# A change to a kernel

A Trainium2 kernel in Tile. Each change is traced through the code before it is run; then its result is given, and at the end why.

## The inputs

From the reference program:

~~~python
D_MODEL = 1024
BATCH = 1
SEQ = 128
DEPTH = 2
DEC_BATCH = 1
DEC_SEQ = 512
PAST_LEN = 128
GRID_W = 64
D_MIX = 1024
Q_BLK = 128
ROPE_BASE = 10000.0
NORM_EPS = 1e-6
NEG_INF = -1e30
F32 = jnp.float32
W_A = 256
H_A = 4
N_A = 64
LORA_W = 64
LORA_A = 64
GN_EPS = 64e-5
W_B = 256
H_B = 4
KV_B = 2
G_B = 2
HD_B = 64
WINDOW = 128
W_C = 256
NB_C = 4
BS_C = 64
CONV_W = 4
C_RG = 8.0
W_D = 256
H_D = 4
DQ_D = 32
HD_D = 64
PROJ_SIZES = (W_A, W_A, W_A, LORA_W, LORA_A, W_A,
              H_B * HD_B, KV_B * HD_B, KV_B * HD_B, W_B,
              W_C, W_C,
              H_D * 2 * DQ_D, H_D * 2 * DQ_D, H_D * HD_D, W_D)
P_TOTAL = 3456
kernel_name = 'hybrid_diffusion_prefix_step'
~~~

The reference program's inputs, by name, type and shape:

~~~text
x_prompt: float32 [1, 128, 1024]
x_sample: float32 [1, 512, 1024]
c: float32 [1, 1024]
cache_win_k: float32 [1, 2, 128, 2, 64]
cache_win_v: float32 [1, 2, 128, 2, 64]
cache_diff_k: float32 [1, 2, 128, 4, 2, 32]
cache_diff_v: float32 [1, 2, 128, 4, 64]
state_rwkv: float32 [1, 2, 2, 4, 64, 64]
state_lru: float32 [1, 2, 2, 256]
c_ctx: float32 [1024]
w_mod: float32 [2, 1024, 3072]
b_mod: float32 [2, 3072]
g_pre: float32 [2, 1024]
g_post: float32 [2, 1024]
w_in: float32 [2, 1024, 3456]
w_out: float32 [2, 1024, 1024]
rwkv_w0: float32 [2, 2, 256]
rwkv_w_up: float32 [2, 2, 64, 256]
rwkv_a0: float32 [2, 2, 256]
rwkv_a_up: float32 [2, 2, 64, 256]
rwkv_k_k: float32 [2, 256]
rwkv_k_a: float32 [2, 256]
rwkv_r_k: float32 [2, 4, 64]
rwkv_gn_g: float32 [2, 256]
rwkv_gn_b: float32 [2, 256]
win_sink: float32 [2, 4]
lru_conv_w: float32 [2, 4, 256]
lru_conv_b: float32 [2, 256]
lru_wa: float32 [2, 2, 4, 64, 64]
lru_ba: float32 [2, 2, 256]
lru_wx: float32 [2, 2, 4, 64, 64]
lru_bx: float32 [2, 2, 256]
lru_lambda: float32 [2, 2, 256]
diff_lambda: float32 [2, 4, 32]
diff_subln_g: float32 [2, 64]
~~~

## The kernel

This version passes the check below. Parts that the changes do not touch are left out, as marked.

~~~python
import itertools
import math
from contextlib import ExitStack, contextmanager
import numpy as np
import concourse.bass as bass
import concourse.tile as tile
from concourse import mybir
F32 = mybir.dt.float32
F32R = mybir.dt.float32r
I32 = mybir.dt.int32
AF = mybir.ActivationFunctionType
ALU = mybir.AluOpType
AX = mybir.AxisListType
PSUM = bass.MemoryType.PSUM
L = 2
D = 1024
T = 640
NT = 5
KC = 8
NCH = 10
EPS = 1e-6
C_ID = 0
C_AT = 128
C_WM = C_AT + 256
C_IND = C_WM + 256
C_SEL = C_IND + 2
# ... lines 27 to 30 left out
C_EYE = C_S32 + 128
NCONST = C_EYE + 64
_o = 0
PCOL = {}
# ... lines 35 to 39 left out
NPAR = _o
NPARK = PCOL["dl"]
DECAY = math.exp(-0.5)
U = 1280
SLOTS = {"HA": 4, "HB": 4, "WP": 3.2, "WQ": 3.2, "ZA": 4, "K": 4, "KPP": 0.2, "F": 10.2, "FA": 4}
N_RAW = 2
RAW = 1024
f = lambda *us: tuple(("F", u) for u in us)
fa = lambda *us: tuple(("FA", u) for u in us)
M_H = (("HA", 0), ("HB", 0))
M_WC = ((("WP", 0), ("WP", 1.6)), (("WQ", 0), ("WQ", 1.6)))
M_WV = fa(0, 1.6)
M_WF = ((("WP", 0), ("WP", 0.8)), (("WP", 1.6), ("WP", 2.4)))
M_SV, M_T1 = ("F", 0), f(9.2, 9.4, 9.6)
M_KF, M_RF, M_KK, M_WA = ("K", 0), ("K", 1), ("K", 2), ("K", 3)
M_TMO = 4
M_DQ = f(6, 5, 7)
M_ST = f(*(6 + 0.2 * k for k in range(10)))
M_RK, M_LORA, M_SEG = ("F", 8), ("F", 9.8), ("K", 3.5)
M_PT = (("ZA", 0), ("ZA", 0.5), ("ZA", 1), ("ZA", 1.5), ("ZA", 2), ("ZA", 2.5))
M_KR = (fa(0, 1), fa(2, 3))
M_AT = ("ZA", 0)
M_BKT = (fa(2, 3), (("K", 0), ("K", 1)))
M_BK = (f(6, 7), f(2, 3))
M_KT = (("F", 2), ("K", 2))
M_X, M_IT, M_Z = (("F", 3), ("WQ", 2)), ((("KPP", 0), ("F", 3.8)), (("KPP", 0), ("WQ", 2.8))), (("F", 3), ("WQ", 2))
M_N = M_NT = f(8, 8)
M_NS, M_Y = (("WQ", 0), ("WQ", 2)), ("WQ", 1)
M_S, M_FIN = (("K", 2.1), ("K", 0)), ("K", 0.8)
M_SQ, M_GN, M_BON = ("WQ", 2), ("K", 2.5), ("WQ", 0)
M_MIX = (("K", 3), None, ("F", 8.05), ("F", 3))
M_EW = f(6, 6.4, 6.8, 7.2)
M_PK, M_CK, M_CKH, M_KPP = ("F", 9.25), ("K", 1.02), ("F", 10), ("KPP", 0)
M_QP, M_KP = (("ZA", 0), ("ZA", 2)), (("ZA", 1), ("ZA", 3))
M_E, M_EP = fa(*(0.8 * k for k in range(5))), ("F", 9.05)
M_CX, M_CV, M_LW, M_LX = ("K", 1.02), ("K", 0), ("K", 2.1), ("K", 2.5)
M_LA, M_LU, M_LQ = f(0, 0.5), f(1, 1.5), f(2, 2.5)
M_WO = (("WQ", 0), ("WQ", 1.6)), (("WP", 0), ("WP", 1.6)), (("K", 0), ("K", 1.6)), (("ZA", 0), ("ZA", 1.6))
M_GP, M_PX, M_PY, M_HF = f(8, 3), f(5.6, 6.4, 7.2, 1), f(4, 4.8, 1.8), f(8.8, 9.2)
# ... lines 79 to 81 left out
HP = 1000
WP1 = 4000
DP1 = 1000
E_BANKS = (3, 6), (2,), (7,), (0, 1)
D_BANKS = (2, 3, 6, 7), (4,)
CUT = 24
F_WO = (8, 24)
DO_BANKS = (6, 7), (2, 3)
LRU_BANKS = (1, 0)
DP_BANKS = (4, 5, 6, 7)
F_BANKS = ((1, 0), (2, 3))
F_TILES = (4, 5, 6, 7, 0, 1)
F_AT = (0, 1, 8, 13, 18, 23)
F_LRU = (4, 8, 12, 16, 20, 23)
LRU_CONV = (1, 1)
LRU_Q = (1, 1, 1, 1)
LRU_U = (0, 1, 0, 1)
LRU_S = (0, 1, 0, 1)
LRU_H = (1, 1)
W_F = 3
OUT_BANKS = (0, 2)
W_O = (1, 1, 1, 1)
E_TILES = (2, 3, 13, 14)
TM_ORDER = (1, 0, 3, 4, 2)
OUT_LAG = 1
SM_BUFS = {"sm": 10, "smr": 8, "smw": 12, "smd": 4}
TM_ALSO = (0, 1, 2, 3)
HALF = (0, 256), (256, 640)
GATE = {0: (1, 0), 1: (1, 1), 2: (3, 0), 3: (3, 1), 6: (2, 0), 7: (2, 1), 13: (0, 0), 14: (0, 1)}
def _consts():
    c = np.zeros((128, NCONST), np.float32)
    c[:, C_ID:C_ID + 128] = np.eye(128, dtype=np.float32)
    s = (np.arange(128) % 64)[:, None]
    t = np.arange(64)[None]
# ... lines 116 to 126 left out
    for dim, co, so in ((64, C_C64, C_S64), (32, C_C32, C_S32)):
        q = dim // 4
        inv = (np.float32(10000.0) ** (-np.arange(0, dim // 2, 2, dtype=np.float32) / np.float32(dim // 2))).astype(np.float32)
        cs, sn = [], []
        for ps in pos:
            ang = ps[:, None] * inv[None]
            cs += [np.cos(ang), np.cos(ang)]
            sn += [-np.sin(ang), np.sin(ang)]
# ... lines 135 to 140 left out
def _perm_gk(n0):
    i = np.arange(256).reshape(2, 2, 64)
    return n0 + i.transpose(1, 0, 2).reshape(-1)
TMC = 6
FMT = 15
def _col_order():
    r = np.arange
    ar, ak, av, wa, ag, bq, bk, bg, cx, cg, dq, dk, dv, dg = (
        0, 256, 512, 768, 896, 1152, 1408, 1664, 1920, 2176, 2432, 2688, 2944, 3200)
    tm = np.concatenate([r(bk, bk + 256), _perm_gk(bq), r(dk, dk + 256), r(dv, dv + 256), r(dq, dq + 256), r(av, av + 256)])
    fm = np.concatenate([_perm_gk(bg), r(dg, dg + 256), r(cx, cx + 256), r(cg, cg + 256),
                         r(ak, ak + 256), r(wa, wa + 128), r(ar, ar + 256), r(ag, ag + 256)])
    return tm, fm
def prepare(inp):
    f = lambda n: np.asarray(inp[n], np.float32)
    o = {}
    o["consts"] = _consts()
# ... lines 158 to 162 left out
    def chunks(w, n):
        a = w.reshape(L, KC, 128, -1, n)
        return np.ascontiguousarray(a.transpose(0, 3, 2, 1, 4))
# ... lines 166 to 173 left out
    def put(n, a):
        par[:, :, PCOL[n]:PCOL[n] + a.shape[2]] = a
    fmv = lambda a: a.reshape(L, -1, 128).transpose(0, 2, 1)
    put("gpre", fmv(f("g_pre")))
    put("bmod", fmv(f("b_mod")))
# ... lines 179 to 190 left out
    put("sub", np.tile(f("diff_subln_g"), (1, 2))[:, :, None])
# ... lines 192 to 207 left out
    return o
OUTS = {"y": (T, D), "nwk": (L, 128, 128), "nwv": (L, 128, 128), "ndk": (L, 128, 256), "ndv": (L, 128, 256),
        "nsr": (L, 128, 4, 64), "nsl": (L, 128, 4)}
def finish(r):
    y = r["y"]
    sr = r["nsr"].reshape(L, 2, 64, 2, 2, 64).transpose(0, 3, 4, 1, 5, 2).reshape(1, L, 2, 4, 64, 64)
    sl = r["nsl"].reshape(L, 128, 2, 2).transpose(0, 2, 3, 1).reshape(1, L, 2, 256)
    c = np.ascontiguousarray
    return (c(y[512:])[None], c(y[:512])[None],
            r["nwk"].reshape(1, L, 128, 2, 64), r["nwv"].reshape(1, L, 128, 2, 64),
            r["ndk"].reshape(1, L, 128, 4, 2, 32), r["ndv"].reshape(1, L, 128, 4, 64), c(sr), c(sl))
class Net:
    def __init__(self, tc, es, I, O, dbg=None):
        self.tc, self.nc, self.I, self.O = tc, tc.nc, I, O
        self.dbg = dbg or {}
        nc = tc.nc
        self.V, self.A, self.G, self.P = nc.vector, nc.scalar, nc.gpsimd, nc.tensor
        self.pool = es.enter_context(tc.tile_pool(name="sb", bufs=1))
        self.ps = es.enter_context(tc.tile_pool(name="ps", bufs=1, space=PSUM))
        self.dram = es.enter_context(tc.tile_pool(name="dr", bufs=1, space=bass.MemoryType.DRAM))
        self.slots = {}
        self.banks = self.ps.tile([128, 8, 512], F32, name="banks")
        self.n = 0
        self.rot = {}
        self.sm_tag = "sm"
        self.w_engs = ("act", self.V), ("act", self.G), ("pool", self.V), ("pool", self.G)
        self.w_eng = self.w_engs[0]
        self.g_banks, self.t_banks = (0, 1), (4, 5)
    def sb(self, shape, tag, bufs=1, dt=F32):
        self.n += 1
        return self.pool.tile(list(shape), dt, tag=tag, bufs=bufs, name=f"{tag}_{self.n}")
    def new(self, *slots, dt=F32):
        for k in slots:
            self.n += 1
            self.slots[k] = dt, self.pool.tile([128, round(SLOTS[k] * U)], dt, tag=k, bufs=1, name=f"{k}_{self.n}")
    def at(self, place, shape, dt=F32):
        has, tile = self.slots[place[0]]
        o, n = round(place[1] * U), math.prod(shape[1:])
        assert o + n <= round(SLOTS[place[0]] * U), (place, shape)
        v = tile[0:shape[0], o:o + n]
        if dt != has:
            v = v.bitcast(dt)
        if len(shape) > 2:
            ax = "abcdef"[:len(shape) - 1]
            v = v.rearrange(f"p ({' '.join(ax)}) -> p {' '.join(ax)}", **dict(zip(ax, shape[1:])))
        return v
    def turn(self, key, places):
        k = self.rot.get(key, 0)
        self.rot[key] = k + 1
        return places[k % len(places)]
    def sm(self, shape, dt=F32):
        return self.sb(shape, self.sm_tag, SM_BUFS[self.sm_tag], dt)
    def psv(self, v, shape):
        v = v[0:shape[0], 0:math.prod(shape[1:])]
        if len(shape) > 2:
            ax = "abcdef"[:len(shape) - 1]
            v = v.rearrange(f"p ({' '.join(ax)}) -> p {' '.join(ax)}", **dict(zip(ax, shape[1:])))
        return v
    def bank(self, b, shape):
        return self.psv(self.banks[:, b, :], shape)
    def pair(self, b, shape=None):
        v = self.banks[:, b:b + 2, :]
        return v if shape is None else self.psv(v.rearrange("p a b -> p (a b)"), shape)
    def pg(self, shape):
        return self.bank(self.turn("g", self.g_banks), shape)
    def pt(self, shape):
        return self.bank(self.turn("t", self.t_banks), shape)
    def pu(self, shape):
        return self.bank(self.turn("u", self.u_banks), shape)
    def pr(self, shape):
        return self.bank(self.turn("r", self.r_banks), shape)
    def prp(self):
        return self.pair(self.turn("rp", self.r_pairs))
    def pp(self):
        return self.pair(self.turn("p", (4, 6)))
    def mm(self, out, lhsT, rhs, start=True, stop=True):
        self.P.matmul(out, lhsT, rhs, start=start, stop=stop)
    def dump(self, name, ap):
        if name in self.dbg:
            self.nc.sync.dma_start(self.dbg[name], ap)
    def rsqrt(self, out, x, scale, eps, E=None):
        V = E or self.V
        n = x.shape[-1]
        size = 10 if n <= 10 else 20
        t = self.sb([128, 3, size], f"rq{size}", 4 if n <= 10 else 2)
        w, y, q = (t[:, k, 0:n] for k in range(3))
        V.tensor_scalar(w, x, scale, eps, op0=ALU.mult, op1=ALU.add)
        V.tensor_scalar(y.bitcast(I32), w.bitcast(I32), -0.5, float(0x5F3759DF), op0=ALU.mult, op1=ALU.add)
        V.tensor_scalar(w, w, -0.5, None, op0=ALU.mult)
        for it in range(3):
            if E is not None:
                V.tensor_scalar(q, y, y, w, op0=ALU.mult, op1=ALU.mult)
            elif n == 1:
# ... lines 301 to 304 left out
            dst = out if it == 2 else y
            if E is not None:
                V.tensor_scalar(dst, q, 1.5, y, op0=ALU.add, op1=ALU.mult)
            else:
                V.scalar_tensor_tensor(dst, q, 1.5, y, op0=ALU.add, op1=ALU.mult)
        return out
    def setup(self):
        nc, I = self.nc, self.I
# ... lines 313 to 323 left out
        self.xd = self.dram.tile([T, D], F32, name="xd")
    def params(self, l):
        nc, I = self.nc, self.I
        p = self.sb([128, NPARK], "par", 2)
        nc.sync.dma_start(p, I["par"][l, :, 0:NPARK])
        return lambda n, j=0, w=1: p[:, PCOL[n] + j:PCOL[n] + j + w]
    def layer_weights(self, l):
        nc, I = self.nc, self.I
        self.lora = self.at(M_LORA, [128, 2, 256])
        nc.sync.dma_start(self.lora, I["lora"][l])
    def mod_chunk(self, l, c, start):
        ps = self.pg([128, 256])
        for h in range(2):
            if start:
                w = self.at(self.turn("mw", M_MW0), [128, 4, 256])
            else:
                w = self.raw()[:, 0:1024].rearrange("p (k n) -> p k n", n=256)
            self.nc.sync.dma_start(w, self.I["w_m"][l, c, :, 4 * h:4 * h + 4])
            for g in range(4):
# ... lines 343 to 346 left out
    def mod_columns(self, s):
        ps = self.pg([128, 2, 2])
        for j in range(2):
            self.mm(ps[:, j, :], s[:, 128 * j:128 * j + 128], self.c[:, C_SEL:C_SEL + 2])
        return ps
    def modulation(self, l, par, start=False):
        V = self.V
        gmul, gadd = self.mod[l]
        for k in range(KC):
            self.mark("modulation")
            ps = self.mod_columns(self.mod_chunk(l, k, start))
            V.tensor_scalar(gadd[:, k, :], ps[:, 0, :], par("bmod", k), None, op0=ALU.add)
            t = self.sb([128, 2], "smm", 2)
            V.tensor_scalar(t, ps[:, 1, :], par("bmod", 8 + k), 1.0, op0=ALU.add, op1=ALU.add)
            V.tensor_scalar(gmul[:, k, :], t, par("gpre", k), None, op0=ALU.mult)
            yield
    def gates(self, l, par):
        gg = self.gg
        for i in range(4):
            self.mark("modulation")
            ps = self.mod_columns(self.mod_chunk(l, KC + i, False))
            for j in range(2):
                k = 2 * i + j
                self.V.tensor_scalar(gg[:, k, :], ps[:, j, :], par("bmod", 16 + k), par("gpost", k), op0=ALU.add, op1=ALU.mult)
            yield
    def mod_tiles(self, l):
        self.mod[l] = self.sb([128, KC, 2], "gmul", 2), self.sb([128, KC, 2], "gadd", 2)
    def gate_rows(self):
        self.gp = [self.at(u, [128, 1024]) for u in M_GP]
        for st in range(2):
            for q in range(2):
                ps = self.bank(self.turn("mod", (6, 7)), [128, 512])
                for k in range(4):
                    self.mm(ps[:, 128 * k:128 * k + 128], self.gg[:, 4 * q + k, st:st + 1].to_broadcast([128, 128]), self.ident)
                self.A.activation(self.gp[st][:, 512 * q:512 * q + 512], ps, AF.Copy)
    def norm(self, x, xn, junk=None):
        ss = self.sb([128, 1], "s1", 6)
        self.A.activation(xn if junk is None else junk, x, AF.Square, accum_out=ss)
        r = self.sb([128, 1], "s1", 6)
        self.rsqrt(r, ss, 1.0 / D, EPS)
        self.V.tensor_scalar(xn, x, r, None, op0=ALU.mult)
    def start(self, par):
# ... lines 389 to 400 left out
        gmul, gadd = self.mod[0]
        for k, _ in enumerate(self.modulation(0, par, True)):
            self.mark("prenorm")
            h = self.at(self.turn("hf", M_HF0), [128, T])
            for st, tk in ((0, slice(0, 512)), (1, slice(512, T))):
                V.tensor_scalar(h[:, tk], xT[:, k, tk], gmul[:, k, st:st + 1], gadd[:, k, st:st + 1], op0=ALU.mult, op1=ALU.add)
            self.split(self.hhi[:, :, k, :], self.hlo[:, :, k, :], h.rearrange("p (i t) -> p i t", t=128), "act")
            yield
    def modulate(self, i, xn, mod, places):
        st = 0 if i < 4 else 1
        gmul, gadd = mod
        tk = slice(i * 128, (i + 1) * 128)
        for q in range(2):
            h = self.at(self.turn("hf", places), [128, 4, 128])
            ps = self.bank(self.turn("mod", (6, 7)), [128, 4, 128])
            for k in range(4):
                self.P.transpose(ps[:, k, :], xn[:, (4 * q + k) * 128:(4 * q + k + 1) * 128], self.ident)
            for k in range(4):
                kk = 4 * q + k
                self.A.activation(h[:, k, :], ps[:, k, :], AF.Identity,
                                  bias=gadd[:, kk, st:st + 1], scale=gmul[:, kk, st:st + 1])
            self.split(self.hhi[:, i, 4 * q:4 * q + 4, :], self.hlo[:, i, 4 * q:4 * q + 4, :], h)
    def split(self, hi, lo, x, eng=None, E=None):
        if eng == "act":
            self.A.activation(hi, x, AF.Copy)
        else:
            self.G.tensor_scalar(hi, x, 1.0, 0.0, op0=ALU.mult, op1=ALU.add)
        (E or self.V).tensor_tensor(lo, x, hi.bitcast(F32), op=ALU.subtract)
    def raw(self):
        self.n += 1
        return self.pool.tile([128, RAW], F32, tag="raw", bufs=N_RAW, name=f"raw_{self.n}")
    def weight(self, pieces, hi, lo):
        for src, sel in pieces:
            k, n = src.shape[1:]
            w = self.raw()[:, 0:k * n].rearrange("p (k n) -> p k n", n=n)
            self.nc.sync.dma_start(w, src)
            self.split(sel(hi), sel(lo), w, *self.w_eng)
        return hi, lo
    def w256(self, src, places=None):
        if places is None:
            places = self.turn("wc", M_WC)
            if self.slots["WQ"][0] != F32R:
                places = M_WC[0]
        if isinstance(src, list):
            n = 128 * len(src)
            pieces = [(a, lambda t, j=j: t[:, :, 128 * j:128 * j + 128]) for j, a in enumerate(src)]
        else:
            n = 256
            pieces = [(src[:, 4 * j:4 * j + 4, :], lambda t, j=j: t[:, 4 * j:4 * j + 4, :]) for j in range(2)]
        return self.weight(pieces, *(self.at(u, [128, KC, n], F32R) for u in places))
    def w128(self, src):
        return self.weight([(src, lambda t: t)], *(self.at(u, [128, KC, 128], F32R) for u in self.turn("wf", M_WF)))
    def gemm_tm(self, ps, ahi, alo, w, k0=0, n=KC, first=True, last=True):
        hi, lo = w
        for k in range(k0, len(ahi)):
            self.mm(ps, ahi[k], hi[k], start=first and k == 0, stop=False)
            self.mm(ps, ahi[k], lo[k], start=False, stop=False)
            self.mm(ps, alo[k], hi[k], start=False, stop=last and k == n - 1)
    def gemm_fm(self, ps, w, j, half, ks=range(KC)):
        hi, lo = w
        c = slice(128 * j, 128 * j + 128)
        t = slice(HALF[half][0] // 128, HALF[half][1] // 128)
        ps = ps.rearrange("p (i t) -> p i t", t=128)
        for k in ks:
            self.mm(ps, hi[:, k, c], self.hhi[:, t, k, :], start=k == 0, stop=False)
            self.mm(ps, hi[:, k, c], self.hlo[:, t, k, :], start=False, stop=False)
            self.mm(ps, lo[:, k, c], self.hhi[:, t, k, :], start=False, stop=k == KC - 1)
    def t1(self, shape):
        return self.at(self.turn("t1", M_T1), shape)
    def rope(self, E, dst, x, i, nh, dim, co, so):
        c = self.c
        cs = c[:, co + i * dim:co + (i + 1) * dim].unsqueeze(1).to_broadcast([128, nh, dim])
        sn = c[:, so + i * dim:so + (i + 1) * dim].rearrange("p (g t s) -> p g t s", g=2, t=2)
        t1 = dst.rearrange("p (h d) -> p h d", d=dim)
        t2 = self.t1([128, 2, nh, 2, dim // 4])
        E.tensor_tensor(t1, x.rearrange("p (h d) -> p h d", d=dim), cs, op=ALU.mult)
        xs = x.rearrange("p (h g t s) -> p t h g s", g=2, t=2, s=dim // 4)
        ds = dst.rearrange("p (h g t s) -> p t h g s", g=2, t=2, s=dim // 4)
        for t in range(2):
            E.tensor_tensor(t2[:, t], xs[:, 1 - t], sn[:, :, t, :].unsqueeze(1).to_broadcast([128, nh, 2, dim // 4]), op=ALU.mult)
            E.tensor_tensor(ds[:, t], ds[:, t], t2[:, t], op=ALU.add)
    def tm_alloc(self, l):
        I, nc = self.I, self.nc
        self.qT = self.at(("F", M_TMO), [128, 2, T])
        kb = self.at(("F", M_TMO + 1), [128, 2, T])
        self.kT = kb[:, 0, :]
        self.bv = kb[:, 1, :].rearrange("p (i n) -> p i n", i=NT)
        self.n += 1
        self.qkv = self.dram.tile([3, 128, NT, 256], F32, tag="qkv", bufs=2, name=f"qkv_{self.n}")
        self.SV = self.at(M_SV, [128, NT, 2, 4, 64])
        ctx = self.sb([128, 2, 128], "ctx")
        self.kTc, self.bvc = ctx[:, 0, :], ctx[:, 1, :]
        nc.sync.dma_start(self.kTc, I["cwk"][l])
        nc.sync.dma_start(self.bvc, I["cwv"][l])
    def tm_chunk(self, l, ch, also=iter(()), w=None):
        w = [[t[:, k, :] for k in range(KC)] for t in w or self.w256(self.I["w_tm"][l, ch])]
        later = None
        for i in (4, 0, 1, 2, 3):
            self.mark("tm_chunk")
            tk = slice(i * 128, i * 128 + 128)
            ps = self.pg([128, 256])
            self.gemm_tm(ps, [self.hhi[:, i, k, :] for k in range(KC)], [self.hlo[:, i, k, :] for k in range(KC)], w)
            if later:
                later()
            later = self.tm_evac(l, ch, i, ps)
            if i in TM_ALSO:
                next(also, None)
        if later:
            later()
    def tm_evac(self, l, ch, i, ps):
        A, nc, O = self.A, self.nc, self.O
        tk = slice(i * 128, i * 128 + 128)
        if ch == 0:
# ... lines 514 to 521 left out
            def rest():
                pt = self.pt([128, 128])
                self.P.transpose(pt, r, self.ident)
                A.activation(self.kT[:, i * 128:i * 128 + 128], pt, AF.Copy)
# ... lines 526 to 532 left out
            def rest():
                pt = self.pt([128, 2, 128])
                for g in range(2):
                    self.P.transpose(pt[:, g, :], r[:, 128 * g:128 * g + 128], self.ident)
                A.activation(self.qT[:, :, tk], pt, AF.Copy)
            return rest
        elif ch in (2, 4):
# ... lines 540 to 544 left out
            else:
                x = self.t1([128, 256])
                A.activation(x, ps, AF.Copy)
                self.rope(self.G, dst, x, i, 8, 32, C_C32, C_S32)
            nc.sync.dma_start(self.qkv[1 if ch == 2 else 0, :, i, :], dst)
        elif ch == 3:
            dst = self.at(self.turn("st", M_ST), [128, 256])
            A.activation(dst, ps, AF.Copy)
            nc.sync.dma_start(self.qkv[2, :, i, :], dst)
            if i == 4:
                nc.sync.dma_start(O["ndv"][l], dst)
# ... lines 556 to 559 left out
    def fm_start(self, l, ts, w, steps):
        ps = {(j, half): self.pr([128, t1 - t0]) for j in range(len(ts)) for half, (t0, t1) in enumerate(HALF)}
        for k, _ in enumerate(steps):
            self.mark("fm1")
            for (j, half), o in ps.items():
                self.gemm_fm(o, w, j, half, (k,))
        for (j, half), o in ps.items():
            self.fm_evac(l, ts[j], half, o)
    def fm(self, l, ts, w):
        for j, t in enumerate(ts):
            for half, (t0, t1) in enumerate(HALF):
                ps = self.pg([128, t1 - t0])
                self.gemm_fm(ps, w, j, half)
                self.fm_evac(l, t, half, ps)
    def fm_evac(self, l, t, half, ps):
        A, V = self.A, self.V
        s = slice(*HALF[half])
        if t in GATE and GATE[t][0] == 1:
            m = GATE[t][1]
            g = self.sb([128, 384], "mt")[:, 0:s.stop - s.start]
# ... lines 580 to 583 left out
        elif t in GATE:
            br, m = GATE[t]
            if m == 0 and half == 0:
                self.mix[br] = self.at(M_MIX[br], [128, 2, T])
            g = self.mix[br][:, m, s]
            A.activation(g, ps, AF.Tanh, scale=0.5)
            V.scalar_tensor_tensor(g, g, 1.0, ps, op0=ALU.add, op1=ALU.mult)
        elif t in (4, 5):
            if t == 4 and half == 0:
                self.cx = self.at(M_CX, [128, 2, 646])
                self.G.memset(self.cx, 0.0)
# ... lines 595 to 600 left out
        elif t in (8, 9):
            if t == 8 and half == 0:
                self.kf = self.at(M_KF, [128, 2, T])
            A.activation(self.kf[:, t - 8, s], ps, AF.Copy)
# ... lines 605 to 609 left out
        elif t in (11, 12):
            if t == 11 and half == 0:
                self.rf = self.at(M_RF, [128, 2, T])
            A.activation(self.rf[:, t - 11, s], ps, AF.Copy)
    def window_probs(self, i, g):
        V, A = self.V, self.A
        tk = slice(i * 128, i * 128 + 128)
        lo, hi = (4, 4) if i == 4 else (max(i - 1, 0), min(i + 1, 3))
        m = (hi - lo + 1) * 128
        n = m + (128 if i < 4 else 0)
# ... lines 620 to 632 left out
        nm = self.sm([128, 2])
        V.tensor_tensor(nm, mx, self.sink8[:, 2 * g:2 * g + 2], op=ALU.max)
        V.tensor_scalar(nm, nm, -0.125, None, op0=ALU.mult)
        s = self.sm([128, 2])
        e = []
        for kv in range(2):
            eh = self.at(self.turn("ew", M_EW), [128, 512])
            A.activation(eh[:, 0:n], ps[:, kv, 0:n], AF.Exp, bias=nm[:, kv:kv + 1], scale=0.125, accum_out=s[:, kv:kv + 1])
            e.append(eh)
        es = self.sm([128, 2])
        V.tensor_tensor(es, self.par("sink", 2 * g, 2), nm, op=ALU.add)
        A.activation(es, es, AF.Exp)
        return i, g, n, lo, hi, e, s, es
    def window_values(self, i, g, n, lo, hi, e, s, es):
        V, A, P = self.V, self.A, self.P
# ... lines 648 to 650 left out
        V.tensor_tensor(es, es, s, op=ALU.add)
# ... lines 652 to 670 left out
        last = None
# ... lines 672 to 682 left out
    def diff_lam(self, l, lam_init):
        V, A = self.V, self.A
# ... lines 685 to 697 left out
    def pd(self, shape):
        return self.bank(self.turn("dp", DP_BANKS), shape)
    def diff_pack(self, l, h):
        A, V, G, P = self.A, self.V, self.G, self.P
# ... lines 702 to 724 left out
        raw = self.at(M_CK, [96, 2, 128])
# ... lines 726 to 731 left out
    def diff_max(self, mx, k, qp, kp, kpp):
        V = self.V
# ... lines 734 to 749 left out
    def diff_shift(self, mx, qp):
        V, A, P = self.V, self.A, self.P
# ... lines 752 to 779 left out
    def diff_values(self, h, b, e, kp):
        V = self.V
        ps = self.pair(2)[:, :, 0:326]
        po = ps[:, :, 0:325].rearrange("p m (i e) -> p m i e", e=65)
        def ends(start):
            for m in range(2):
                self.mm(ps[:, m, :], self.zero[96:97, 0:1].to_broadcast([1, 128]), kp[96:97, 0, 0:326], start=start, stop=not start)
# ... lines 787 to 807 left out
        for _ in range(2):
# ... lines 809 to 814 left out
    def diff(self, l, lam_init):
        V, G, P = self.V, self.G, self.P
# ... lines 817 to 821 left out
        self.dvc = self.sb([128, 4, 65], "ctx")
        self.zero = self.sb([128, 1], "zero", 1, F32R)
# ... lines 824 to 830 left out
        order = (NT, 0, 1, 2, 3, 4)
        packs = nxt = None
        last = None
# ... lines 834 to 859 left out
    def diff_out(self, m):
        for j0, n in ((0, 4), (4, 1)):
            pt = self.bank(self.turn("do", DO_BANKS[m]), [128, n * 128])
            for j in range(n):
                self.P.transpose(pt[:, 128 * j:128 * j + 128], self.dy[:, j0 + j, 128 * m:128 * m + 128], self.ident)
            mx = self.mix[3][:, m, j0 * 128:(j0 + n) * 128]
            self.V.scalar_tensor_tensor(mx, pt, self.par("sub"), mx, op0=ALU.mult, op1=ALU.mult)
    def stt(self, pool, out, x, c, y, op0, op1, tmp=None):
        if not pool:
            self.V.scalar_tensor_tensor(out, x, c, y, op0=op0, op1=op1)
            return
        t = out if tmp is None else tmp
        if op0 == ALU.add:
            self.G.tensor_scalar(t, x, 1.0, c, op0=ALU.mult, op1=op0)
        else:
            self.G.tensor_scalar(t, x, c, 0.0, op0=op0, op1=ALU.add)
        self.G.tensor_tensor(out, t, y, op=op1)
    def lru(self, l):
        V, A, G = self.V, self.A, self.G
# ... lines 879 to 915 left out
        for m in range(2):
# ... lines 917 to 943 left out
            for d in range(2):
                j = 2 * d + m
                (G if LRU_S[j] else V).tensor_tensor(u[d], u[d], q[d], op=ALU.mult)
                for t0, n, init in ((0, 512, h0h[:, j:j + 1]), (512, 128, 0.0)):
                    sl = slice(t0, t0 + n)
                    rv = (lambda z: z[:, sl]) if d == 0 else (lambda z: z[:, sl][:, ::-1])
                    V.tensor_tensor_scan(rv(q[d]), rv(a[d]), rv(u[d]), init, op0=ALU.mult, op1=ALU.add)
                col = 639 if d == 0 else 512
                V.tensor_scalar(fin[:, j:j + 1], q[d][:, col:col + 1], 2.0, None, op0=ALU.mult)
            E = G if LRU_H[m] else V
# ... lines 954 to 959 left out
    def rwkv_norm(self):
        V, A, G, P = self.V, self.A, self.G, self.P
# ... lines 962 to 988 left out
    def rwkv_bonus(self, d):
        V = self.V
# ... lines 991 to 1001 left out
    def rwkv_pre(self, d):
        V, A, G = self.V, self.A, self.G
# ... lines 1004 to 1014 left out
        for m in range(2):
# ... lines 1016 to 1031 left out
            A.activation(pc, pc, AF.Exp, scale=-1.0)
            v3 = lambda z: z.rearrange("p (a b) -> p a b", b=64)
            eP, eN = v3(tw), v3(pc)
            V.tensor_copy(self.eC[:, d, m, :], eP[:, :, 63 if d == 0 else 0])
            kk, kf, rf = v3(self.kk[:, m, :]), self.kf[:, m, :], v3(self.rf[:, m, :])
            KR = self.KR[d, m] = self.at(M_KR[d][m], [128, NCH, 2, 64])
# ... lines 1038 to 1044 left out
            BK = self.bk[d, m] = self.at(M_BK[d][m], [128, NT, 4, 64])
            e4 = eN.rearrange("p (i a) b -> p i a b", a=2)
            v4 = lambda z: z.rearrange("p (i a b) -> p i a b", a=2, b=64)
            k = BK[:, :, 0:4:3, :]
            V.tensor_scalar(k, v4(ta), ka[:, m:m + 1], ka[:, 2 + m:3 + m], op0=ALU.mult, op1=ALU.add)
# ... lines 1050 to 1054 left out
    def rwkv_mats(self, d):
        V = self.V
        AT = self.AT[d] = self.at(M_AT, [128, 2, NT, 4, 128])
# ... lines 1058 to 1069 left out
    def rwkv_ends(self, d):
        A, G, P = self.A, self.G, self.P
        flat = {m: self.bk[d, m].rearrange("p i a b -> p (i a b)") for m in range(2)}
        for m in range(2):
# ... lines 1074 to 1076 left out
            for c0 in range(0, NCH, 4):
                n = min(4, NCH - c0)
                pt = self.pr([128, 4, 128])
                for c in range(c0, c0 + n):
                    P.transpose(pt[:, c - c0, :], flat[m][:, c * 128:c * 128 + 128], self.ident)
                A.activation(t[:, c0:c0 + n, :], pt[:, 0:n, :], AF.Copy)
    def rwkv_keys(self, d):
        A, P, AT, SV = self.A, self.P, self.AT[d], self.SV
        KT = self.KT = self.at(M_KT[d], [128, NT, 4, 64])
        for i in range(NT):
            kt = self.pr([64, 2, 2, 128])
            for p in range(2):
                for m in range(2):
                    P.transpose(kt[:, p, m, :], self.KR[d, m][:, 2 * i + p, 0, :], self.ident)
            for p in range(2):
                base = 64 * (1 - p)
                A.activation(KT[base:base + 64, i], kt[:, p].rearrange("p m (h e) -> p (m h) e", h=2), AF.Copy)
        for i0 in range(0, NT, 2):
            n = min(2, NT - i0)
            pa = self.pr([128, 2, 4, 64])
            for i in range(i0, i0 + n):
                for h in range(4):
                    for p in range(2):
                        base, nat = 64 * (1 - p), 64 * p
                        self.mm(pa[base:base + 64, i - i0, h, :], AT[nat:nat + 64, p, i, h, 0:64], SV[nat:nat + 64, i, p, h, :])
            for p in range(2):
                rw = slice(64 * (1 - p), 64 * (1 - p) + 64)
                A.activation(SV[rw, i0:i0 + n, p], pa[rw, 0:n], AF.Copy)
    def rwkv_inv(self, d):
        V, A, G, nc = self.V, self.A, self.G, self.nc
        AT = self.AT[d]
        self.n += 1
        xd, nd, ntd = (self.dram.tile([80, 32, 32], F32, tag=f"inv{k}", bufs=2, name=f"inv{k}_{self.n}") for k in range(3))
        quad = [(p, b, slice(20 * (2 * p + b), 20 * (2 * p + b) + 20), slice(64 * (1 - p) + 32 * b, 64 * (1 - p) + 32 * b + 32))
                for p in range(2) for b in range(2)]
        blk = lambda p, b, rw: AT[rw, p, :, :, 32 * b:32 * b + 32].rearrange("p i h t -> p (i h) t")
        for p, b, us, rw in quad:
            nc.sync.dma_start(xd[us].rearrange("u s t -> s u t"), blk(p, b, rw))
        X, N = self.at(M_X[d], [80, 32, 32]), self.at(M_N[d], [80, 32, 32])
        nc.sync.dma_start(X, xd)
        G.memset(N, 0.0)
        G.memset(N.rearrange("p s t -> p (s t)")[:, 0:1024:33], 1.0)
        for j in (range(31, 0, -1) if d == 0 else range(31)):
            rows, cols = (slice(0, j), slice(j, 32)) if d == 0 else (slice(j + 1, 32), slice(0, j + 1))
            nr = rows.stop - rows.start
            cut = CUT if d == 0 else 32 - CUT
            parts = [(slice(cols.start, min(cut, cols.stop)), d), (slice(max(cut, cols.start), cols.stop), 1 - d)]
            for cs, e in parts:
                n = cs.stop - cs.start
                if n > 0:
                    E = (G, V)[e]
                    t = self.at(M_IT[d][e], [80, nr, n])
                    E.tensor_tensor(t, X[:, rows, j:j + 1].to_broadcast([80, nr, n]),
                                    N[:, j:j + 1, cs].to_broadcast([80, nr, n]), op=ALU.mult)
                    E.tensor_tensor(N[:, rows, cs], N[:, rows, cs], t, op=ALU.subtract)
        V.tensor_copy(X, N.rearrange("p s t -> p t s"))
        nc.sync.dma_start(nd, N)
        nc.sync.dma_start(ntd, X)
        NT_ = self.at(M_NT[d], [128, 20, 32])
        for p, b, us, rw in quad:
            nc.sync.dma_start(blk(p, b, rw), nd[us].rearrange("u s t -> s u t"))
            if b == d:
                nc.sync.dma_start(NT_[rw], ntd[us].rearrange("u s t -> s u t"))
        ps = self.prp()[:, :, 0:320].rearrange("p a (u t) -> p a u t", t=32)
        z = self.at(M_Z[d], [128, 20, 32])
        co = 32 * (1 - d)
        rows = []
        for p in range(2):
            base = 64 * (1 - p)
            rows.append((slice(base + 32 * d, base + 32 * d + 32), slice(base + 32 * (1 - d), base + 32 * (1 - d) + 32)))
        for u in range(20):
            for p in range(2):
# ... lines 1149 to 1162 left out
    def step(self, d, c):
        return c if d == 0 else (7 - c if c < 8 else 17 - c)
    def rwkv_solve(self, d):
        V, A, G, P = self.V, self.A, self.G, self.P
        AT, KT, SV = self.AT[d], self.KT, self.SV
        NS = self.NS[d] = self.at(M_NS[d], [128, NCH, 2, 64])
# ... lines 1169 to 1172 left out
        for i0 in range(0, NT, 2):
            n = min(2, NT - i0)
            for i in range(i0, i0 + n):
                pw = self.pr([128, 4, 2, 64])
# ... lines 1177 to 1196 left out
            for m in range(2):
                KR = self.KR[d, m][:, 2 * i0:2 * i0 + 2 * n].rearrange("q (i p) a t -> q p i a t", p=2)
# ... lines 1199 to 1221 left out
    def rwkv_chain(self, l):
        V, A, G, nc = self.V, self.A, self.G, self.nc
        S = self.S = [self.at(u, [128, 8, 2, 64]) for u in M_S]
# ... lines 1225 to 1248 left out
    def rwkv_read(self, l):
        V = self.V
        for i0, n in ((0, 4), (4, 1)):
            ps = self.prp().rearrange("q a (i m t) -> q a i m t", i=4, m=2)
            for i in range(i0, i0 + n):
                for hp in range(2):
                    for m in range(2):
                        rw = slice(64 * hp, 64 * hp + 64)
                        for p in range(2):
                            c = 2 * i + p
                            o = ps[64 * p:64 * p + 64, hp, i - i0, m, :]
                            if i < 4:
                                self.mm(o, self.KR[0, m][rw, c, 1, :], self.S[0][rw, self.step(0, c), m, :], start=True, stop=False)
                                self.mm(o, self.KR[1, m][rw, c, 1, :], self.S[1][rw, self.step(1, c), m, :], start=False, stop=True)
                            else:
                                d = 1 - p
# ... lines 1265 to 1268 left out
    def rwkv_out(self, l):
# ... lines 1270 to 1294 left out
        E = V
# ... lines 1296 to 1303 left out
    def split_mix(self, b):
        hi, lo = (t[:, :, 2 * b:2 * b + 2, :].rearrange("p i k t -> p k i t") for t in (self.hhi, self.hlo))
        self.split(hi, lo, self.mix[b].rearrange("p k (i t) -> p k i t", t=128))
# ... lines 1307 to 1311 left out
        for _ in self.wo_steps:
# ... lines 1313 to 1323 left out
        def part(i, n, k0, k1, **flags):
            self.gemm_tm(ys[i][:, n // 2, 256 * (n % 2):256 * (n % 2) + 256],
                         *([t[:, i, k, :] for k in range(k1)] for t in (self.hhi, self.hlo)), self.wo[n], k0, KC, **flags)
        def ends(start):
            for a in range(2):
                self.mm(ys[0][:, a, :], self.zero[96:97, 0:1].to_broadcast([1, 128]),
                        self.hhi[96:97, 0, 0:4, :].rearrange("p k t -> p (k t)"), start=start, stop=not start)
# ... lines 1331 to 1347 left out
    def out_weights(self, l):
        self.wo = {}
        for n in range(4):
# ... lines 1351 to 1356 left out
            for h in range(2):
                self.mark("wo")
                self.w_eng = self.w_engs[self.turn("wo", W_O)]
                self.weight([(self.I["w_o"][l, n, :, 4 * h:4 * h + 4, :], lambda x: x[:, 4 * h:4 * h + 4, :])], *t)
            self.w_eng = eng
            yield
    def post(self, l, tiles, ys, xs):
        V, A, nc = self.V, self.A, self.nc
        n = len(tiles)
        ss = self.sb([128, n], "s1", 6)
        yo = {}
        for j, i in enumerate(tiles):
            xs[i] = self.at(self.turn("px", M_PX), [128, 1024])
            nc.sync.dma_start(xs[i], (self.I["x0"] if l == 0 else self.xd)[i * 128:(i + 1) * 128, :])
            ys[i] = ys[i].rearrange("p a b -> p (a b)")
            yo[i] = self.at(self.turn("py", M_PY), [128, 1024])
            A.activation(yo[i], ys[i], AF.Square, accum_out=ss[:, j:j + 1])
        r = self.sb([128, n], "s1", 6)
        self.rsqrt(r, ss, 1.0 / D, EPS)
        for j, i in enumerate(tiles):
            x = xs[i]
            V.scalar_tensor_tensor(yo[i], ys[i], r[:, j:j + 1], self.gp[0 if i < 4 else 1], op0=ALU.mult, op1=ALU.mult)
            self.G.tensor_tensor(x, x, yo[i], op=ALU.add)
            nc.sync.dma_start((self.xd if l + 1 < L else self.O["y"])[i * 128:(i + 1) * 128, :], x)
    def post_norm(self, tiles, xs, mod):
        n = len(tiles)
        ss = self.sb([128, n], "s1", 6)
        yo = {i: self.at(self.turn("py", M_PY), [128, 1024]) for i in tiles}
        for j, i in enumerate(tiles):
            self.A.activation(yo[i], xs[i], AF.Square, accum_out=ss[:, j:j + 1])
        r = self.sb([128, n], "s1", 6)
        self.rsqrt(r, ss, 1.0 / D, EPS)
        for j, i in enumerate(tiles):
            self.V.tensor_scalar(yo[i], xs[i], r[:, j:j + 1], None, op0=ALU.mult)
            self.modulate(i, yo[i], mod, M_HF)
    def mark(self, label):
        pass
    def run(self):
        self._l = 0
        self.mark("setup")
        self.setup()
        par = self.params(0)
        self.new("F", "FA", "ZA", "K")
        self.mod = {}
        self.mod_tiles(0)
        self.new("HA", "HB", "WP", "WQ", dt=F32R)
        self.hhi, self.hlo = (self.at(u, [128, NT, KC, 128], F32R) for u in M_H)
        for l in range(L):
            par = self.layer(l, par)
    def layer(self, l, par):
        lam_init = 0.8 - 0.6 * math.exp(-0.3 * l)
        I = self.I
        self._l = l
# ... lines 1410 to 1414 left out
        if l:
            self.new("ZA", "K")
            self.new("WQ", dt=F32R)
        self.new("KPP")
        self.layer_weights(l)
        self.tm_alloc(l)
# ... lines 1421 to 1423 left out
        if l + 1 < L:
            nxt = self.params(l + 1)
            self.mod_tiles(l + 1)
            mods.append(self.modulation(l + 1, nxt))
        mods = itertools.chain(*mods)
        if l:
            self.g_banks = (2, 3)
            self.tm_chunk(l, 5, w=self.wv)
            self.new("FA")
            self.g_banks = (0, 1)
        self.mark("fm1")
        for ts in ((8, 9), (10, 11), (12,)):
            self.mark("fm1")
            w = self.w256([I["w_fm"][l, t] for t in ts])
            if l == 0 and ts[0] == 8:
                self.fm_start(l, ts, w, self.start(par))
            else:
                self.fm(l, ts, w)
            if ts[0] == 8:
                with self.first():
                    self.mark("rwkv_norm")
                    self.rwkv_norm()
        if l == 0:
            self.tm_chunk(l, 5)
        with self.first():
            for name in ("pre", "bonus", "mats", "ends", "inv", "keys"):
                self.stage(name, 0)
        self.sm_tag = "sm"
        for n, ch in enumerate(TM_ORDER):
            if n == 2:
                self.new("WQ")
            self.tm_chunk(l, ch, mods)
        self.r_banks, self.r_pairs = D_BANKS
        with self.first():
            self.stage("solve", 0)
        self.r_banks, self.r_pairs, self.t_banks, self.g_banks = E_BANKS
        with self.first():
            for name in ("pre", "mats", "ends", "inv", "keys", "solve"):
                self.stage(name, 1)
        self.sm_tag = "smw"
# ... lines 1464 to 1469 left out
        for _ in win:
            pass
        self.r_banks, self.r_pairs = (2, 3), (2,)
        with self.first():
            self.mark("rwkv_chain")
            self.rwkv_chain(l)
# ... lines 1476 to 1480 left out
        self.sm_tag = "sm"
        self.new("ZA", "KPP", dt=F32R)
        self.w_eng = self.w_engs[W_F]
        tiles = iter(F_TILES)
        lru = self.lru(l)
        self.wo_steps = self.out_weights(l)
        for n, _ in enumerate(self.early(self.diff(l, lam_init), DP1)):
            for _ in range(F_AT.count(n)):
                t = next(tiles)
                self.mark("fm2")
                self.fm(l, (t,), self.w128(I["w_fm"][l, t]))
            for _ in range(F_LRU.count(n)):
                next(lru, None)
            for _ in range(F_WO.count(n)):
                next(self.wo_steps)
        for _ in itertools.chain(lru, mods):
            pass
        self.out(l, self.mod.get(l + 1))
        return nxt
    def early(self, steps, offset):
        while True:
            with self.tc.high_priority(offset=offset):
                try:
                    next(steps)
                except StopIteration:
                    return
            yield
    @contextmanager
    def first(self):
        tag, self.sm_tag = self.sm_tag, "smr"
        with self.tc.high_priority(offset=HP):
            yield
        self.sm_tag = tag
    def stage(self, name, d):
        self.mark(f"rwkv_{name}{d}_")
        getattr(self, "rwkv_" + name)(d)
def body(tc, I, O, dbg=None):
    with ExitStack() as es:
        Net(tc, es, I, O, dbg).run()
def context(nc):
    return tile.TileContext(nc, schedule_with_timeline_sim=True)
def kernel(**inputs):
    import concourse.bacc as bacc
    from concourse.bass_utils import run_bass_kernel_spmd
    nc = bacc.Bacc("TRN2", target_bir_lowering=False, num_devices=1)
    arrays = prepare(inputs)
    I = {n: nc.dram_tensor(f"in_{n}", a.shape, F32, kind="ExternalInput").ap() for n, a in arrays.items()}
    O = {n: nc.dram_tensor(f"out_{n}", s, F32, kind="ExternalOutput").ap() for n, s in OUTS.items()}
    with context(nc) as tc:
        body(tc, I, O)
    r = run_bass_kernel_spmd(nc, [{f"in_{n}": a for n, a in arrays.items()}], core_ids=[0])
    return finish({n: r.results[0][f"out_{n}"] for n in OUTS})
~~~

## The check

Each version is built for the chip and then run in the instruction-level simulator with its race detector on. The run must end, and the outputs must be finite and agree with the reference within bounds. A version can fail by a data race, a semaphore race, a deadlock, NaN or inf, wrong values, a read of memory that it has not written, or a refusal by the build. The simulator fills memory that was never written with NaN and refuses most reads of bytes that still belong to an earlier tile. Tile gives a tile its slot at its first write; tiles of one tag take their slots in the order in which the code first writes them, while other ready work may be reordered; a deadlock over slots is found when the kernel is built.

## Change 1, to the kernel above

~~~diff
--- before.py
+++ after.py
@@ -1,3 +1,4 @@
+import heapq
 import itertools
 import math
 from contextlib import ExitStack, contextmanager
@@ -1514,9 +1515,103 @@
     def stage(self, name, d):
         self.mark(f"rwkv_{name}{d}_")
         getattr(self, "rwkv_" + name)(d)
+ENGINES = "PE", "DVE", "Activation", "Pool", "SP"
+SEEN = {"PE": 0.2, "DVE": 0.1, "Activation": 0.12, "Pool": 0.1}
+NEXT = {"DVE": 0.06, "Activation": 0.06, "Pool": 0.06}
+def _width(a):
+    return math.prod(k for _, k in list(a.ap)[1:])
+def _engine(i):
+    return str(i.engine).split(".")[-1]
+def _length(i):
+    e, kind = _engine(i), type(i).__name__[4:]
+    aps = [a for a in (*i.outs, *i.ins) if hasattr(a, "ap")]
+    n = max(_width(a) for a in aps)
+    psum = any(a.memref.startswith("banks") for a in aps)
+    if e == "PE":
+        n, m, k = _width(i.ins[0]), _width(i.ins[1]), list(i.ins[0].ap)[0][1]
+        if i.ins[0].dtype == F32R and k > 64:
+            return max(m / 1200, n / 2300 + 0.008)
+        if k <= 64 and m <= 64:
+            return max(0.025, n / 2400) * (1 if k > 32 else 0.7)
+        return max(m / 1200 + 0.004, n / 1200 + 0.003) * (0.3 if m <= 32 else 0.6 if m <= 64 else 1)
+    if e == "Activation":
+        return 0.21 + 0.0008 * n
+    if e == "Pool":
+        return 0.24 + 0.00208 * n if kind == "TensorTensor" else 0.28 + 0.00083 * n if kind != "Memset" else 0.11 + 0.00082 * n
+    return (0.16 if psum else 0.3) + 0.00106 * n
+def _list_schedule(names, engine, length, deps, size):
+    succ, left = {n: [] for n in names}, {}
+    for n in names:
+        left[n] = len(deps[n])
+        for x in deps[n]:
+            succ[x].append(n)
+    seen = lambda n, s: 0.0 if engine[n] == engine[s] != "SP" else SEEN.get(engine[n], 0.0)
+    todo, tail, free = [n for n in names if not left[n]], {}, dict(left)
+    for n in todo:
+        for s in succ[n]:
+            free[s] -= 1
+            if not free[s]:
+                todo.append(s)
+    for n in reversed(todo):
+        own = length[n] + (2.0 + size[n] / 220 if engine[n] == "SP" else 0.0)
+        tail[n] = own + max((tail[s] + seen(n, s) for s in succ[n]), default=0.0)
+    rank = {n: (-tail[n], k) for k, n in enumerate(names)}
+    idle, link, ready = dict.fromkeys(ENGINES, 0.0), 0.0, dict.fromkeys(names, 0.0)
+    come, here, out = {e: [] for e in ENGINES}, {e: [] for e in ENGINES}, []
+    for n in names:
+        if not left[n]:
+            heapq.heappush(come[engine[n]], (0.0, rank[n], n))
+    while len(out) < len(names):
+        t, e = min((idle[e] if here[e] else max(idle[e], come[e][0][0]), e) for e in ENGINES if here[e] or come[e])
+        while come[e] and come[e][0][0] <= t:
+            _, r, n = heapq.heappop(come[e])
+            heapq.heappush(here[e], (r, n))
+        _, n = heapq.heappop(here[e])
+        out.append(n)
+        end = t + length[n]
+        idle[e] = end + NEXT.get(e, 0.0)
+        if e == "SP":
+            link = max(link, t + 1.2) + size[n] / 220
+            end = link + 0.6
+        for s in succ[n]:
+            ready[s] = max(ready[s], end + seen(n, s))
+            left[s] -= 1
+            if not left[s]:
+                heapq.heappush(come[engine[s]], (ready[s], rank[s], s))
+    return out
+def plan(I, O):
+    import concourse.bacc as bacc
+    nc = bacc.Bacc("TRN2", target_bir_lowering=False, num_devices=1)
+    I, O = ({n: nc.dram_tensor(f"{p}_{n}", a.shape, F32, kind=k).ap() for n, a in x.items()}
+            for p, x, k in (("in", I, "ExternalInput"), ("out", O, "ExternalOutput")))
+    with tile.TileContext(nc, schedule_with_timeline_sim=True) as tc:
+        with ExitStack() as es:
+            Net(tc, es, I, O).run()
+        trace = list(nc.cur_bb.bb.instructions)
+    names = [i.name for i in trace if _engine(i) in ENGINES and i.outs and hasattr(i.outs[0], "ap")]
+    place = {i.name: k for k, i in enumerate(trace)}
+    known = set(names)
+    trace = {i.name: i for i in trace}
+    engine = {n: _engine(trace[n]) for n in names}
+    length = {n: 0.08 if engine[n] == "SP" else _length(trace[n]) for n in names}
+    size = {n: math.prod(k for _, k in trace[n].outs[0].ap) / 256 if engine[n] == "SP" else 0.0 for n in names}
+    deps = {n: {d for d, _ in nc.dependency_edges(n)} & known for n in names}
+    return [place[n] for n in _list_schedule(names, engine, length, deps, size)]
+def follow(tc, order):
+    trace = list(tc.nc.cur_bb.bb.instructions)
+    last = {}
+    for k in order:
+        i = trace[k]
+        e = _engine(i)
+        if e in last:
+            tc.add_manual_dep(i, last[e].name, mybir.DependencyInfo(mybir.DependencyClass.NoSync, mybir.DependencyReason.DATA),
+                              reason="plan")
+        last[e] = i
 def body(tc, I, O, dbg=None):
+    order = plan(I, O)
     with ExitStack() as es:
         Net(tc, es, I, O, dbg).run()
+    follow(tc, order)
 def context(nc):
     return tile.TileContext(nc, schedule_with_timeline_sim=True)
 def kernel(**inputs):
~~~

### Trace

1. The diff, hunk by hunk.
 - `import heapq`: a standard module, used only by the list scheduler.
 - `ENGINES`, `SEEN`, `NEXT`, `_width`, `_engine`, `_length`: a host-side time model. No buffer is touched.
 - `_list_schedule`: turns names, engines, lengths, edges and sizes into one order. Host only.
 - `plan`: builds the whole net a second time on a scratch `nc`, records the trace, reads `nc.dependency_edges(n)` and returns trace positions.
 - `follow`: in the real build, chains each engine's instructions (PE, DVE, Activation, Pool, SP) in the planned order with NoSync edges. No tile, bank, shape or index is altered.
 - `body`: calls `plan` before the net and `follow` after it.

2. Do the two builds trace the same instructions? Both run `Net(tc, es, I, O).run()` with the same constants; `rot`, `slots` and `n` are instance attributes, so nothing carries over. `dbg` is None in `kernel`, and `dump` then emits nothing. `place` records positions before the scratch context exits, and `follow` indexes `trace[k]` before the real one exits. Position k names the same instruction in both, provided the unprinted parts of `Net` keep no global state. The mapping closes.

3. Are the DRAM handles legal in the scratch build? `plan` reads `a.shape` from the access patterns in `I` and `O`, and creates `in_*` and `out_*` on another `nc`. Names cannot clash across two `nc` objects. `Net` receives the scratch handles, since the comprehension rebinds `I, O`. This closes.

4. Can the NoSync chain remove a needed wait? `add_manual_dep` only adds edges. Data waits between engines stay with Tile, which generates all semaphores, and same-engine hazards keep their own edges. DMA completion is not implied by SP order, as the Trainium skill says for DMAs on one engine, but the real data edges remain beside the NoSync ones. No race comes from this.

5. Does `_list_schedule` return an order consistent with its own edges? A node enters `come` only when `left` reaches 0, and leaves `here` once. `out` therefore is a topological order of `deps`. If `deps` were the only constraint, the five chains together with `deps` would be acyclic, since all of them agree with `out`.

6. Are there constraints outside `deps`? Slots are one. `raw` reads `tag="raw", bufs=N_RAW` with `N_RAW = 2`. Every `weight` call makes a fresh raw tile for each of its pieces, fills it by `self.nc.sync.dma_start(w, src)`, and reads it in `split`. Raw tile 3 needs the slot of tile 1 or 2, so it waits until that tile's two split instructions are done. A tile gets its slot at its first write, during scheduling, and tiles of one tag are first written in code order. `_list_schedule` has no tag, no slot count and no release: its arguments are `names, engine, length, deps, size`.

7. Could the slot waits be inside `deps`? The edges come from the access history of a tile, and raw tile 3 is a different tile from raw tile 1. Releases depend on all accessors and are separate items; `names` keeps only items whose engine is in `ENGINES` and whose first output has an `ap`, and `& known` drops every edge to anything else without carrying it through. An edge from a release to raw tile 3's load would thus be lost. The edges are read after the scratch context exits, so the scheduler might have written direct slot edges by then; no printed line shows that it does.

8. The SP order without those edges, by hand. A raw load reads an external input and writes a new tile; if no edge in `deps` reaches it, `left` is 0 and it enters `come["SP"]` at time 0.0.
 - First trips: with `length` 0.08 per SP entry, SP issues one ready load every 0.08 us, the longest tail first. Layer 0's weights come early.
 - Middle: raw loads of layer 1's `w_tm` and `w_fm` would then also be ready at 0.0, so they too would go out in this opening run. A hundred loads take 8 us of model time.
 - Later: `nc.sync.dma_start(xd[us]..., blk(p, b, rw))` of `rwkv_inv(0)` depends on `rwkv_mats`, hence on layer 0's GEMMs. It becomes ready well after those loads would have left the heap.
 So on the SP chain, loads of layer 1 raw tiles would stand before layer 0's `xd` store.

9. Does that close a cycle? Take a late raw load of layer 1. Its slot needs the split of an earlier raw tile. That split writes `WP` or `WQ`, whose previous contents are read by an earlier GEMM of layer 1. That GEMM reads `self.hhi`, which for layer 1 comes from `post_norm` after layer 0's `out`, hence after `rwkv_solve(0)`, hence after the `xd` store and the `nd` reload. Those would stand behind the raw load on SP. The load waits for the store through the slot, and the store waits for the load through `follow`'s edge. No instruction on the ring can start.

10. Is the code-order rule also broken? `rank` goes by `tail`, not by tag order. In layer 0, `tm_chunk(l, ch, mods)` interleaves modulation raw loads for layer 1 with `w_tm` loads; they have different tails. If no edge in `deps` orders them, a raw tile with the longer tail goes out before one traced earlier. Tag order wants the opposite, and the SP chain would then forbid it. That would be a second ring, of two loads.

11. The other reused tiles: `self.new("ZA", "K")` at `l = 1` reuses a `bufs=1` tag, and `sm`, `s1` and `rq10` rotate over 4 to 12 slots. Their first writes carry data edges, so their planned position is nearer to code order, yet nothing printed holds them to it.

12. Other failures. Memory does not grow, and no operand is new, so space and legality are unaffected. The values computed are unaltered in any order that runs. The omitted lines do not alter the slot argument.

13. Weighing. Races, values and space close. What stays open is the pinned engine order made from edges that show no slot reuse and no tag order, against two raw slots and loads with no input dependency. If the post-exit edges do carry slot waits and tag order, the order is feasible and the kernel passes; that would be unseen behaviour. On the printed lines the build should find a cycle over slots first, so the forecast is a deadlock.

Verdict before the run: it deadlocks (chance of passing: 42 in 100).

### Result

The version deadlocked.

~~~text
DeadlockException: Deadlock detected!
Tile zero_377_9613 (needed by I-9614, InstMemset from kernel.py::825) is waiting for a slot of tag 'zero' of pool 'sb' (bufs=1); all of that tag's slots are held by zero_185_4061.
Tile ctx_184_4060 (needed by I-4066, InstDMACopy from kernel.py::828) is waiting for a slot of tag 'ctx' of pool 'sb' (bufs=1); all of that tag's slots are held by ctx_18_90.
If the tiles on a line above must be live at the same time, raise bufs= for their tag or give some of them another tag.
  line 1624, in kernel: with context(nc) as tc:
~~~

## Trying a fix

Steps 6, 9 and 11 found this fault: `deps` carries no slot reuse. The message shows it on bufs=1 tags: `zero_377_9613`, first written by memset I-9614, waits for `zero_185_4061`, and `ctx_184_4060`, written by I-4066, waits for `ctx_18_90`. Edges are added for step 10's tag order too.

~~~diff
--- before.py
+++ after.py
@@ -228,4 +228,5 @@
         self.dram = es.enter_context(tc.tile_pool(name="dr", bufs=1, space=bass.MemoryType.DRAM))
         self.slots = {}
+        self.made = {}
         self.banks = self.ps.tile([128, 8, 512], F32, name="banks")
         self.n = 0
@@ -237,8 +238,10 @@
     def sb(self, shape, tag, bufs=1, dt=F32):
         self.n += 1
+        self.made[f"{tag}_{self.n}"] = tag, bufs
         return self.pool.tile(list(shape), dt, tag=tag, bufs=bufs, name=f"{tag}_{self.n}")
     def new(self, *slots, dt=F32):
         for k in slots:
             self.n += 1
+            self.made[f"{k}_{self.n}"] = k, 1
             self.slots[k] = dt, self.pool.tile([128, round(SLOTS[k] * U)], dt, tag=k, bufs=1, name=f"{k}_{self.n}")
     def at(self, place, shape, dt=F32):
@@ -430,4 +433,5 @@
     def raw(self):
         self.n += 1
+        self.made[f"raw_{self.n}"] = "raw", N_RAW
         return self.pool.tile([128, RAW], F32, tag="raw", bufs=N_RAW, name=f"raw_{self.n}")
     def weight(self, pieces, hi, lo):
@@ -488,4 +492,5 @@
         self.bv = kb[:, 1, :].rearrange("p (i n) -> p i n", i=NT)
         self.n += 1
+        self.made[f"qkv_{self.n}"] = "qkv", 2
         self.qkv = self.dram.tile([3, 128, NT, 256], F32, tag="qkv", bufs=2, name=f"qkv_{self.n}")
         self.SV = self.at(M_SV, [128, NT, 2, 4, 64])
@@ -1108,4 +1113,5 @@
         AT = self.AT[d]
         self.n += 1
+        self.made.update({f"inv{k}_{self.n}": (f"inv{k}", 2) for k in range(3)})
         xd, nd, ntd = (self.dram.tile([80, 32, 32], F32, tag=f"inv{k}", bufs=2, name=f"inv{k}_{self.n}") for k in range(3))
         quad = [(p, b, slice(20 * (2 * p + b), 20 * (2 * p + b) + 20), slice(64 * (1 - p) + 32 * b, 64 * (1 - p) + 32 * b + 32))
@@ -1580,4 +1586,31 @@
                 heapq.heappush(come[engine[s]], (ready[s], rank[s], s))
     return out
+def _slot_edges(trace, made):
+    uses, held, prior, edges = {}, {}, {}, {}
+    for k, i in enumerate(trace):
+        if _engine(i) not in ENGINES or not i.outs or not hasattr(i.outs[0], "ap"):
+            continue
+        for a in (*i.outs, *i.ins):
+            if not hasattr(a, "ap"):
+                continue
+            t = str(a.memref)
+            while t and t not in made:
+                t = t.rpartition("_")[0]
+            if t:
+                uses.setdefault(t, []).append((k, i.name))
+    for t, us in uses.items():
+        tag, bufs = made[t]
+        at, n = us[0]
+        e = edges.setdefault(n, set())
+        if prior.get(tag, n) != n:
+            e.add(prior[tag])
+        prior[tag] = n
+        h = held.setdefault(tag, [])
+        if len(h) >= bufs:
+            old = min(h, key=lambda x: uses[x][-1][0])
+            h.remove(old)
+            e.update(x for k, x in uses[old] if k < at)
+        h.append(t)
+    return edges
 def plan(I, O):
     import concourse.bacc as bacc
@@ -1587,8 +1620,10 @@
     with tile.TileContext(nc, schedule_with_timeline_sim=True) as tc:
         with ExitStack() as es:
-            Net(tc, es, I, O).run()
+            net = Net(tc, es, I, O)
+            net.run()
         trace = list(nc.cur_bb.bb.instructions)
     names = [i.name for i in trace if _engine(i) in ENGINES and i.outs and hasattr(i.outs[0], "ap")]
     place = {i.name: k for k, i in enumerate(trace)}
+    slots = _slot_edges(trace, net.made)
     known = set(names)
     trace = {i.name: i for i in trace}
@@ -1596,5 +1631,5 @@
     length = {n: 0.08 if engine[n] == "SP" else _length(trace[n]) for n in names}
     size = {n: math.prod(k for _, k in trace[n].outs[0].ap) / 256 if engine[n] == "SP" else 0.0 for n in names}
-    deps = {n: {d for d, _ in nc.dependency_edges(n)} & known for n in names}
+    deps = {n: ({d for d, _ in nc.dependency_edges(n) if place.get(d, len(place)) < place[n]} | slots.get(n, set())) & known for n in names}
     return [place[n] for n in _list_schedule(names, engine, length, deps, size)]
 def follow(tc, order):
~~~

Each tagged tile's first write now follows the previous first write of its tag and every recorded use of the tile whose slot it takes. All edges point forward in the trace, so the planned order exists and frees each slot in time. The risk is that `memref` names no tile after the scratch exit, that an operand is missing from `ins`, or that the trace itself overfills a tag. Chance of passing: 70 in 100.

The patched version deadlocked.

~~~text
DeadlockException: Deadlock detected!
Tile ZA_179_4049 (needed by I-4335, InstMemset from kernel.py::711) is waiting for a slot of tag 'ZA' of pool 'sb' (bufs=1); all of that tag's slots are held by ZA_8_79.
Tile raw_63_1279 (needed by I-1280, InstDMACopy from kernel.py::441) is waiting for a slot of tag 'raw' of pool 'sb' (bufs=2); all of that tag's slots are held by raw_56_712, raw_62_1275.
Tile lsm_381_9816 (needed by I-9823, InstMemset from kernel.py::909) is waiting for a slot of tag 'lsm' of pool 'sb' (bufs=1); all of that tag's slots are held by lsm_189_4264.
If the tiles on a line above must be live at the same time, raise bufs= for their tag or give some of them another tag.
  line 1659, in kernel: with context(nc) as tc:
~~~

### A second try, on top of the first

The first try's cause holds, but its patch fell short. `zero` and `ctx` are gone from the message. `_slot_edges` ties slot reuse and tag order only to the access that comes first in the trace. A tile written piecewise has later writes to other bytes, with no data edge to that first one. `_list_schedule` can put such a write first. I-4335 is likely one: a memset at line 711, 286 numbers after `ZA_179_4049` was made, waiting for `ZA_8_79`. I-9823 on `lsm_381_9816`, waiting for `lsm_189_4264`, likely is another. `raw_63_1279` rightly waits for a slot that `raw_56_712` or `raw_62_1275` holds; a split of these likely stands behind a memset in its engine's chain. The repair has to put every other access of a tile behind its first one, which carries the slot edges. One loop does this for all tags.

~~~diff
--- before.py
+++ after.py
@@ -1603,4 +1603,7 @@
         at, n = us[0]
         e = edges.setdefault(n, set())
+        for _, x in us:
+            if x != n:
+                edges.setdefault(x, set()).add(n)
         if prior.get(tag, n) != n:
             e.add(prior[tag])
~~~

With the loop, no recorded access of a tile is planned before its slot is free, whichever bytes it touches. The added edges run forward in the trace, so they cannot close a ring in the list scheduler. What remains open is a tile made in a left-out line without an entry in `made`, possibly `lsm`, an operand absent from `ins`, or a tag whose slots overfill in code order. Chance of passing: 74 in 100.

The patched version passed the check.

The patch cures the fault for the check; the patched version was not run on a chip. The loop is all that differs between the two tries, so their runs show that it was needed on top of the first patch. The loop holds every other recorded access of a tile behind its first access in the planned order, which is more than the slot rule asks. Try 1's "frees each slot in time" was false: it deadlocked. That I-4335 and I-9823 are later writes, and that a split stands behind one of them, is a guess at left-out lines.

## Why change 1 failed

The rule is the check's slot text: a tile gets its slot at its first write. The engine chains must therefore form no ring with the waits of that first write, whichever bytes it touches: it waits for every user of the old tile, and first writes of one tag keep code order. A planned order that has all of these before that write is enough. Without the chains Tile was free to run the old tile's readers first; that protected the same lines in the passing kernel.

On a chip. The build stops while the instructions are being ordered, so no program exists and nothing reaches a chip.

The trace in hindsight. Steps 6 and 7 decided the case, finding no slots or releases in `_list_schedule`. Steps 8 to 10 carried it onto `raw`; the first message names `zero` and `ctx`, so those rings are not what that run shows.

Step 11 is false where it says of the other reused tiles "Their first writes carry data edges": it omitted `ctx` and `zero`. `nc.sync.dma_start(self.kTc, I["cwk"][l])` reads only an input, and I-9614 is a memset. The `ctx` tile that waits in the message is another one: line 828 lies in `diff`, so it is the tile of `self.dvc`. Try 1 credits step 11 with the fault without this correction; its sound part is that nothing printed holds those writes to code order.

Step 7's doubt is settled: the edges read after the scratch exit did not suffice. The patched version adds tag-order edges together with slot edges. The lines that write `zero`, `ctx`, `ZA` and `lsm` at the places the messages name are left out.

To carry over. When a change pins each engine's order from a dependency list, check that the chains form no ring with the waits for slots and with the code order of first writes within a tag. Look at whichever write of a tile the plan puts first, not only the one that comes first in the code, and start with `bufs=1` tags written by a memset or an input load.
